# Gate-loop attention: PSUM buffer used to turn branch-b query heads, and the Vector engine's order of bias/top and divide steps

A Trainium2 kernel in raw Bass, reviewed for correctness before it was run.

## The reference

~~~python
import math
import jax, jax.numpy as jnp
from jax import lax
import numpy as np
D_MODEL = 2048
BATCH = 1
SEQ = 256
DEPTH = 1
CHUNK = 64
HEAD_DIM = 64
N_HEADS_A = 16
N_KV_A = 4
GROUP_A = N_HEADS_A // N_KV_A
WINDOW = 128
WINDOW_CHUNKS = WINDOW // CHUNK
N_HEADS_B = 16
IDX_HEADS = 16
IDX_DIM = 64
TOPK = 256
QBLOCK = 128
NUM_BUCKETS = 32
MAX_DISTANCE = 128
FFN_DIM = 5504
EPS = 1e-6
Q_A_W = N_HEADS_A * HEAD_DIM
KV_A_W = N_KV_A * HEAD_DIM
Q_B_W = N_HEADS_B * HEAD_DIM
KV_B_W = HEAD_DIM
QI_W = IDX_HEADS * IDX_DIM
KI_W = IDX_DIM
WI_W = IDX_HEADS
IN_SIZES = (Q_A_W, KV_A_W, KV_A_W, Q_B_W, KV_B_W, KV_B_W, QI_W, KI_W, WI_W, D_MODEL, D_MODEL)
IN_COLS = sum(IN_SIZES)
SPLIT_POINTS = tuple(int(v) for v in np.cumsum(IN_SIZES)[:-1])
kernel_name = "hybrid_swa_sink_dsa_macaron_block"
def rms_norm(x, g):
    xf = x.astype(jnp.float32)
    y = xf * lax.rsqrt(jnp.mean(xf * xf, axis=-1, keepdims=True) + EPS)
    return (y * g.astype(jnp.float32)).astype(x.dtype)
def swiglu(h, w1, w3, w2):
    return (jax.nn.silu(h @ w1) * (h @ w3)) @ w2
def t5_bucket(rel):
    half = NUM_BUCKETS // 2
    max_exact = half // 2
    n = jnp.abs(rel)
    nf = jnp.maximum(n, 1).astype(jnp.float32)
    large = max_exact + (jnp.log(nf / max_exact) / math.log(MAX_DISTANCE / max_exact)
                         * (half - max_exact)).astype(jnp.int32)
    large = jnp.minimum(large, half - 1)
    return jnp.where(rel > 0, half, 0) + jnp.where(n < max_exact, n, large)
def _shift_chunks(t, j):
    if j == 0:
        return t
    pad = [(0, 0), (j, 0)] + [(0, 0)] * (t.ndim - 2)
    return jnp.pad(t, pad)[:, :t.shape[1]]
def window_attention(q, k, v, q_gain, k_gain, sinks, bias_tab):
    B, S = q.shape[0], q.shape[1]
    n_c = S // CHUNK
    w = WINDOW_CHUNKS * CHUNK
    q = rms_norm(q, q_gain).astype(jnp.float32).reshape(B, n_c, CHUNK, N_KV_A, GROUP_A, HEAD_DIM)
    k = rms_norm(k, k_gain).astype(jnp.float32).reshape(B, n_c, CHUNK, N_KV_A, HEAD_DIM)
    v = v.astype(jnp.float32).reshape(B, n_c, CHUNK, N_KV_A, HEAD_DIM)
    kw = jnp.concatenate([_shift_chunks(k, j) for j in range(WINDOW_CHUNKS - 1, -1, -1)], axis=2)
    vw = jnp.concatenate([_shift_chunks(v, j) for j in range(WINDOW_CHUNKS - 1, -1, -1)], axis=2)
    logits = jnp.einsum('bcqkgd,bcskd->bckgqs', q, kw) * (HEAD_DIM ** -0.5)
    qpos = jnp.arange(CHUNK)
    kpos = jnp.arange(w) - (WINDOW_CHUNKS - 1) * CHUNK
    bias = bias_tab.astype(jnp.float32)[t5_bucket(kpos[None, :] - qpos[:, None])]
    bias = bias.transpose(2, 0, 1).reshape(N_KV_A, GROUP_A, CHUNK, w)
    logits = logits + bias[None, None]
    valid = (jnp.arange(n_c)[:, None] * CHUNK + kpos[None, :]) >= 0
    logits = jnp.where(valid[None, :, None, None, None, :], logits, -jnp.inf)
    sink = sinks.astype(jnp.float32).reshape(N_KV_A, GROUP_A)[None, None, :, :, None, None]
    m = jnp.maximum(jnp.max(logits, axis=-1, keepdims=True), sink)
    p = jnp.exp(logits - m)
    denom = jnp.sum(p, axis=-1, keepdims=True) + jnp.exp(sink - m)
    out = jnp.einsum('bckgqs,bcskd->bcqkgd', p / denom, vw)
    return out.reshape(B, S, N_HEADS_A * HEAD_DIM)
def sparse_attention(q, k, v, qi, ki, wi, q_gain, k_gain, bias_tab):
    B, S = q.shape[0], q.shape[1]
    n_q = S // QBLOCK
    top = min(TOPK, S // 4)
    q = rms_norm(q, q_gain).astype(jnp.float32)
    k = rms_norm(k, k_gain).astype(jnp.float32)
    v = v.astype(jnp.float32)
    ki = ki.astype(jnp.float32)
    wi = wi.astype(jnp.float32) * (IDX_HEADS ** -0.5) * (IDX_DIM ** -0.5)
    tab = bias_tab.astype(jnp.float32)
    kchunk = jnp.arange(S) // CHUNK
    gather = jax.vmap(lambda t, i: t[i])
    def to_blocks(t):
        return t.reshape((B, n_q, QBLOCK) + t.shape[2:]).swapaxes(0, 1)
    def one_block(args):
        qb, qib, wib, blk = args
        tpos = blk * QBLOCK + jnp.arange(QBLOCK)
        tchunk = tpos // CHUNK
        adm = kchunk[None, :] <= tchunk[:, None]
        s_h = jax.nn.relu(jnp.einsum('bqhd,bsd->bqhs', qib.astype(jnp.float32), ki))
        score = jnp.einsum('bqhs,bqh->bqs', s_h, wib)
        score = jnp.where(adm[None], score, -jnp.inf)
        _, sel = lax.top_k(score, top)
        ok = (sel // CHUNK) <= tchunk[None, :, None]
        kg = gather(k, sel)
        vg = gather(v, sel)
        logits = jnp.einsum('bqhd,bqkd->bqhk', qb, kg) * (HEAD_DIM ** -0.5)
        bias = tab[t5_bucket(sel - tpos[None, :, None])]
        logits = logits + bias.transpose(0, 1, 3, 2)
        logits = jnp.where(ok[:, :, None, :], logits, -jnp.inf)
        p = jax.nn.softmax(logits, axis=-1)
        out = jnp.einsum('bqhk,bqkd->bqhd', p, vg)
        return out.reshape(B, QBLOCK, N_HEADS_B * HEAD_DIM)
    outs = lax.map(one_block, (to_blocks(q), to_blocks(qi), to_blocks(wi),
                               jnp.arange(n_q, dtype=jnp.int32)))
    return outs.swapaxes(0, 1).reshape(B, S, N_HEADS_B * HEAD_DIM)
def setup_inputs(seed: int = 0) -> dict:
    key = jax.random.key(seed)
    ks = jax.random.split(key, 24)
    f32 = jnp.float32
    def w(k, shape, fan_in):
        return jax.random.normal(k, shape, f32) * (fan_in ** -0.5)
    def gain(k, shape):
        return 1.0 + 0.1 * jax.random.normal(k, shape, f32)
    L = DEPTH
    return {
        "x": jax.random.normal(ks[0], (BATCH, SEQ, D_MODEL), f32),
        "norm_ffn1": gain(ks[1], (L, D_MODEL)),
        "w1_ffn1": w(ks[2], (L, D_MODEL, FFN_DIM), D_MODEL),
        "w3_ffn1": w(ks[3], (L, D_MODEL, FFN_DIM), D_MODEL),
        "w2_ffn1": w(ks[4], (L, FFN_DIM, D_MODEL), FFN_DIM),
        "norm_mix": gain(ks[5], (L, D_MODEL)),
        "w_in": w(ks[6], (L, D_MODEL, IN_COLS), D_MODEL),
        "q_norm_a": gain(ks[7], (L, HEAD_DIM)),
        "k_norm_a": gain(ks[8], (L, HEAD_DIM)),
        "sinks_a": 0.5 * jax.random.normal(ks[9], (L, N_HEADS_A), f32),
        "q_norm_b": gain(ks[10], (L, HEAD_DIM)),
        "k_norm_b": gain(ks[11], (L, HEAD_DIM)),
        "rel_bias": 0.5 * jax.random.normal(ks[12], (NUM_BUCKETS, N_HEADS_A + N_HEADS_B), f32),
        "w_branch_a": w(ks[13], (L, Q_A_W, D_MODEL), Q_A_W),
        "w_branch_b": w(ks[14], (L, Q_B_W, D_MODEL), Q_B_W),
        "w_out": w(ks[15], (L, D_MODEL, D_MODEL), D_MODEL),
        "norm_ffn2": gain(ks[16], (L, D_MODEL)),
        "w1_ffn2": w(ks[17], (L, D_MODEL, FFN_DIM), D_MODEL),
        "w3_ffn2": w(ks[18], (L, D_MODEL, FFN_DIM), D_MODEL),
        "w2_ffn2": w(ks[19], (L, FFN_DIM, D_MODEL), FFN_DIM),
    }
def reference(x, norm_ffn1, w1_ffn1, w3_ffn1, w2_ffn1, norm_mix, w_in, q_norm_a, k_norm_a,
              sinks_a, q_norm_b, k_norm_b, rel_bias, w_branch_a, w_branch_b, w_out,
              norm_ffn2, w1_ffn2, w3_ffn2, w2_ffn2):
    B, S = x.shape[0], x.shape[1]
    bias_a = rel_bias[:, :N_HEADS_A]
    bias_b = rel_bias[:, N_HEADS_A:]
    for l in range(DEPTH):
        h = rms_norm(x, norm_ffn1[l])
        x = x + 0.5 * swiglu(h, w1_ffn1[l], w3_ffn1[l], w2_ffn1[l])
        h = rms_norm(x, norm_mix[l])
        proj = h @ w_in[l]
        qa, ka, va, qb, kb, vb, qi, ki, wi, ga, gb = jnp.split(proj, SPLIT_POINTS, axis=-1)
        ya = window_attention(qa.reshape(B, S, N_HEADS_A, HEAD_DIM),
                              ka.reshape(B, S, N_KV_A, HEAD_DIM),
                              va.reshape(B, S, N_KV_A, HEAD_DIM),
                              q_norm_a[l], k_norm_a[l], sinks_a[l], bias_a).astype(x.dtype)
        yb = sparse_attention(qb.reshape(B, S, N_HEADS_B, HEAD_DIM), kb, vb,
                              qi.reshape(B, S, IDX_HEADS, IDX_DIM), ki, wi,
                              q_norm_b[l], k_norm_b[l], bias_b).astype(x.dtype)
        merged = (jax.nn.sigmoid(ga) * (ya @ w_branch_a[l])
                  + jax.nn.sigmoid(gb) * (yb @ w_branch_b[l]))
        x = x + merged @ w_out[l]
        h = rms_norm(x, norm_ffn2[l])
        x = x + 0.5 * swiglu(h, w1_ffn2[l], w3_ffn2[l], w2_ffn2[l])
    return x
_drawn_inputs = setup_inputs
def setup_inputs(seed=0):
    import zlib
    import numpy as np
    out = dict(_drawn_inputs(seed))
    spreads = {}
    factors = {'q_norm_a': 6.531, 'k_norm_a': 7.277, 'sinks_a': 8.0, 'q_norm_b': 4.942, 'k_norm_b': 5.361}
    for name, (base, spread) in spreads.items():
        noise = np.random.default_rng([zlib.crc32(name.encode()), seed]).standard_normal(out[name].shape)
        drawn = base * np.exp(spread * noise) if base else spread * noise
        out[name] = __import__('jax').numpy.asarray(drawn.astype(out[name].dtype))
    for name, factor in factors.items():
        out[name] = (out[name] * factor).astype(out[name].dtype)
    return out
~~~

## The kernel before

This version passed the check below.

Parts that the change does not touch are left out, as marked.

~~~python
import concourse.bass as bass
from concourse import mybir
from contextlib import ExitStack
def macaron_block(nc, t, out):
    f32 = mybir.dt.float32
    f32r = mybir.dt.float32r
    ALU = mybir.AluOpType
    ACT = mybir.ActivationFunctionType
    AX = mybir.AxisListType
    P = 128
    S, D = t["x"].shape
    F = t["w1_ffn1"].shape[1]
    M = S // P
    N = 512
    KD = D // P
    KF = F // P
    XN = D // N
    FN = F // N
    TAIL = F - FN * N
    PAIR = 2
    RING = 4
    EPS = 1e-6
    HD = 64
    HEADS, KV, GROUP = 16, 4, 4
    IDX = 16
    TOPK = 64
    QA, KA, VA, QB, KB, VB, QI, KI, WI, GATES = 0, 1024, 1280, 1536, 2560, 2624, 2688, 3712, 3776, 3792
    HEAD_COLS = [KB, KB + 2 * N, KB + N]
    SHORT = GATES - HEAD_COLS[1]
    IN_CHUNKS = 8 + 2 * XN
    IN_UNITS = KD // PAIR
    MASKED = -1e30
    TAKEN = -3e38
    REL = 384
    JOBS = [("a", 0), ("a", 1), ("b", 0), ("b", 1)]
    FIRST_JOB = 3
    FIRST_HEAD = 3
    PER_GATE_STEPS = 25
    UP_UNITS = 2 * KD // PAIR
    DOWN_UNITS = (KF + 1) // PAIR
    UP1 = 0
    DOWN1 = UP1 + (FN + 1) * UP_UNITS
    IN = DOWN1 + XN * DOWN_UNITS
    BRANCH = IN + IN_CHUNKS * IN_UNITS
    OUT = BRANCH + XN * IN_UNITS
    UP2 = OUT + XN * IN_UNITS
    DOWN2 = UP2 + (FN + 1) * UP_UNITS
    ALL_UNITS = DOWN2 + XN * DOWN_UNITS
# ... lines 49 to 51 left out
    TURN_IN = TURN_DOWN1 + XN
    TURN_BRANCH = TURN_IN + XN
    TURN_OUT = TURN_BRANCH + XN
    DIRECT = 3
# ... lines 56 to 59 left out
    with ExitStack() as ctx:
        def sb(name, shape, dt=f32):
            return ctx.enter_context(nc.sbuf_tensor(name, shape, dt))
        def pb(name, shape):
            return ctx.enter_context(nc.psum_tensor(name, shape, f32))
        def sem(name):
            return ctx.enter_context(nc.semaphore(name))
# ... lines 67 to 82 left out
        mask_b = sb("mask_b", [P, S])
        gains = sb("gains", [P, 4])
        sinks = sb("sinks", [P, HEADS])
        head_sq = sb("head_sq", [P, M * 10])
# ... lines 87 to 96 left out
        G_BYTES = (KF + 1) * S * 4
        MIXER = 2 * KD * S * 4
        TEMPS = MIXER + M * 2 * D * 4
# ... lines 100 to 111 left out
        qt_a = at("qt_a", [P, 2, S], TEMPS + 5120)
        qt_b = at("qt_b", [P, 2, S], TEMPS + 7168)
        kt_a = at("kt_a", [P, S], TEMPS + 9216)
        kt_b = at("kt_b", [P, S], TEMPS + 10240)
# ... lines 116 to 129 left out
        bias_dram = nc.dram_tensor("bias_dram", (P, 2 * HEADS, S), f32, kind="Internal").ap()
        line_dram = nc.dram_tensor("line_dram", (32, REL), f32, kind="Internal").ap()
        pair_a = pb("pair_a", [P, M, N])
        pair_b = pb("pair_b", [P, M, N])
        turn = pb("turn", [P, N // P, S])
        att = pb("att", [P, M * N])
        turn_flat = turn[:].rearrange("p b n -> p (b n)")
        att_turn = att[:].rearrange("p (b n) -> p b n", b=N // P)
        raw_landed = [sem(f"raw_landed{i}") for i in range(RING)]
        high_ready = sem("high_ready")
# ... lines 140 to 182 left out
        gains_ready = sem("gains_ready")
        qk_ready = sem("qk_ready")
        logits_made = sem("logits_made")
        logits_biased = sem("logits_biased")
        top_ready = sem("top_ready")
        probs_ready = sem("probs_ready")
        probs_turned = sem("probs_turned")
        probs_t_ready = sem("probs_t_ready")
        values_made = sem("values_made")
        y_ready = sem("y_ready")
        merged_a = sem("merged_a")
        block = ctx.enter_context(nc.Block())
# ... lines 195 to 260 left out
        def _(act):
            def weights_high(base, c, per, u, k=PAIR, first=False):
                slot, filled = place(base, c, per, u)
                act.wait_ge(raw_landed[slot], filled * 16 + 16)
                if not first:
                    act.wait_ge(units_done, count(base, c, per, u) - RING)
                nc.scalar.activation(w_high[:, slot, 0:k], w_raw[:, slot, 0:k], ACT.Copy).then_inc(high_ready, 1)
            def settle():
                act.sem_inc(settled, 1)
            def part_high(dst, number, src=turn):
                act.wait_ge(turned, number + 1)
                settle()
                nc.scalar.activation(dst, src[:], ACT.Copy).then_inc(turned_high, 1)
            def square(n, number):
                act.wait_ge(x_ready, number + 1)
# ... lines 276 to 280 left out
            def silu_of_chunk(base, c, done, cols, turn0):
# ... lines 282 to 284 left out
                for m in range(M):
                    last = nc.scalar.activation(silu[:, m, 0:cols], pair_a[:, m, 0:cols], ACT.Silu,
                                                scale=rstd[:, m:m + 1])
                last.then_inc(silu_ready, 1)
            def ffn(up, down, turn_up, turn_down, done, x0, direct, final):
# ... lines 290 to 335 left out
            act.wait_ge(line_made, 1)
            nc.scalar.activation(line[:], att[0:32, 0:REL], ACT.Copy).then_inc(line_copied, 1)
            ffn(UP1, DOWN1, TURN_UP1, TURN_DOWN1, 1, 0, 0, False)
            def columns(s, cols, col, done):
                act.wait_ge(units_done, done)
                act.wait_ge(rstd_ready, 2)
                settle()
                pair = pair_b if s % 2 else pair_a
                for m in range(M):
                    last = nc.scalar.activation(proj[:, m, bass.ds(col, cols)], pair[:, m, 0:cols], ACT.Copy,
                                                scale=rstd[:, m:m + 1])
                last.then_inc(columns_out, 1)
            def gate_columns(s, col, done):
                act.wait_ge(units_done, done)
                settle()
                pair = pair_b if s % 2 else pair_a
                for m in range(M):
                    last = nc.scalar.activation(gates[:, m, bass.ds(col, N)], pair[:, m, :], ACT.Tanh,
                                                scale=rstd_half[:, m:m + 1])
                last.then_inc(columns_out, 1)
            for s in range(3):
                for b in range(2 if s == 0 else 0, IN_UNITS):
                    weights_high(IN, 0, IN_UNITS, s * IN_UNITS + b + RING)
                    if s == 2 and b == 6:
                        act.wait_ge(gains_ready, 1)
                        act.wait_ge(heads_turned, 1)
                        nc.scalar.activation(kt_i[:], att[:, 0:S], ACT.Copy)
                        nc.scalar.activation(kt_b[:], att[:, N:N + S], ACT.Copy, scale=gains[:, 3:4]).then_inc(idx_keys_ready, 1)
                columns(s, SHORT if s == 1 else N, HEAD_COLS[s], IN + (s + 1) * IN_UNITS)
            act.sem_inc(idx_relu, 2)
            with act.Fori(0, 2) as j:
                for b in range(2 * IN_UNITS):
                    weights_high(IN + 3 * IN_UNITS, j, 2 * IN_UNITS, b + RING)
                    if b == FIRST_HEAD - 1:
                        act.wait_ge(idx_q_turned, j + 1)
                        nc.scalar.activation(qt_i, turn[:], ACT.Copy).then_inc(idx_q_ready, 1)
                    if FIRST_HEAD <= b < FIRST_HEAD + 8:
                        h = b - FIRST_HEAD
                        act.wait_ge(idx_logits, j * 8 + (h + 1))
                        act.wait_ge(idx_scored, j * 8 + (h + 1))
                        nc.scalar.activation(relu_sb[:, h % 2, :], att[:, (h % 2) * N:(h % 2) * N + REL],
                                             ACT.Relu).then_inc(idx_relu, 1)
                    if b % IN_UNITS == IN_UNITS - 1:
                        half = b // IN_UNITS
                        columns(3 + half, N, j * (2 * N) + half * N, j * (2 * IN_UNITS) + (IN + (4 + half) * IN_UNITS))
            for b in range(IN_UNITS):
                weights_high(IN, 0, IN_UNITS, 7 * IN_UNITS + b + RING)
            columns(7, N, 4 * N, IN + 8 * IN_UNITS)
            def exps(i, job, kind, m):
                k = S if m else P
                buf = job % 2
                act.wait_ge(top_ready, i * 4 + (job + 1))
                for r in range(GROUP):
                    last = nc.scalar.activation(logits[:, r * k:(r + 1) * k], logits[:, r * k:(r + 1) * k], ACT.Exp,
                                                bias=neg_top[:, buf, r:r + 1], accum_out=den[:, buf, r:r + 1])
                if kind == "a":
                    last = nc.scalar.activation(sink_exp[:, buf, :], sink_gap[:, buf, :], ACT.Exp)
                last.then_inc(probs_ready, 1)
            with act.Fori(0, XN) as i:
                for b in range(2 * IN_UNITS):
                    for job, (kind, m) in enumerate(JOBS):
                        if b == FIRST_JOB + 3 * job + 1:
                            exps(i, job, kind, m)
                    weights_high(IN + 8 * IN_UNITS, i, 2 * IN_UNITS, b + RING)
                    if b == FIRST_JOB - 1:
                        act.wait_ge(qk_a_turned, i + 1)
                        nc.scalar.activation(qt_a[:], turn[:, 0:2, :], ACT.Copy, scale=gains[:, 0:1])
                        nc.scalar.activation(kt_a[:], turn[:, 2, :], ACT.Copy, scale=gains[:, 1:2]).then_inc(qk_ready, 1)
                    if b == FIRST_JOB + 4:
                        act.wait_ge(heads_turned, i + 2)
                        nc.scalar.activation(qt_b[:], turn[:, 0:2, :], ACT.Copy, scale=gains[:, 2:3]).then_inc(qk_ready, 1)
                    for job, (kind, m) in enumerate(JOBS):
                        if b == FIRST_JOB + 3 * job + 2:
                            blocks = GROUP * (2 if m else 1)
                            act.wait_ge(probs_turned, i * 4 + (job + 2))
                            nc.scalar.activation(probs_t[:, 0:blocks * P], turn_flat[:, 0:blocks * P],
                                                 ACT.Copy).then_inc(probs_t_ready, 1)
                    if b % IN_UNITS == IN_UNITS - 1:
                        half = b // IN_UNITS
                        gate_columns(half, i * (2 * N) + half * N, i * (2 * IN_UNITS) + (IN + (9 + half) * IN_UNITS))
            for n in range(XN):
                for b in range(IN_UNITS):
                    if n == 0 and b == 0:
                        part_high(h_high[:, 0:4, :], TURN_BRANCH - 3, att_turn)
                        part_high(h_high[:, 4:8, :], TURN_BRANCH - 2)
                    weights_high(BRANCH, 0, IN_UNITS, n * IN_UNITS + b + RING)
                    if n == 0 and b in (1, 3):
                        block = {1: 2, 3: 3}[b]
                        part_high(h_high[:, 4 * block:4 * block + 4, :], TURN_BRANCH - 3 + block)
                    if n and b == 1:
                        part_high(m_high[:, 4 * (n - 1):4 * n, :], TURN_BRANCH + n)
            for n in range(XN):
                for b in range(IN_UNITS):
                    weights_high(OUT, 0, IN_UNITS, n * IN_UNITS + b + RING)
                    if b == 1:
                        dst = h_high[:, 4 * (n - 1):4 * n, :] if n else m_high[:, 4 * (XN - 1):4 * XN, :]
                        part_high(dst, TURN_OUT + n)
                square(n, XN + n)
            for b in range(2):
                weights_high(UP2, 0, IN_UNITS, b + RING)
            part_high(h_high[:, 4 * (XN - 1):4 * XN, :], TURN_UP2)
            ffn(UP2, DOWN2, TURN_UP2, TURN_DOWN2, 3, 2 * XN, DIRECT, True)
            act.wait_ge(out_done, 16 * XN)
        @block.vector
        def _(dve):
            class Steps:
                def __init__(self, base=0):
                    self.base, self.k = base, 0
                @property
                def n(self):
                    return self.base + self.k
                def issue(self, instruction):
                    self.k += 1
                    instruction.then_inc(small_done, 1)
                def wait_but(self, left):
                    dve.wait_ge(small_done, self.n - left)
                def step(self, instruction):
                    self.issue(instruction)
                    self.wait_but(0)
# ... lines 455 to 463 left out
            def weights_low(base, c, per, u, k=PAIR):
                slot, _ = place(base, c, per, u)
                dve.wait_ge(high_ready, count(base, c, per, u))
                nc.vector.tensor_tensor(w_low[:, slot, 0:k], w_raw[:, slot, 0:k], w_high[:, slot, 0:k].bitcast(f32),
                                        ALU.subtract).then_inc(low_ready, 1)
            def part_low(dst, high, number, src=turn):
                dve.wait_ge(turned_high, number + 1)
                nc.vector.tensor_tensor(dst, src[:], high.bitcast(f32), ALU.subtract).then_inc(turned_low, 1)
# ... lines 472 to 493 left out
            def gained(n, blocks_turned, gains_in):
# ... lines 495 to 503 left out
                last.then_inc(pending_ready, 1)
            def add_to_x(n, factor, done, pair, x_before, blocks_turned=0, gains_in=None):
                dve.wait_ge(units_done, done)
                for m in range(M):
                    x_part = x_sb[:, m, n * N:(n + 1) * N]
                    last = nc.vector.scalar_tensor_tensor(x_part, pair[:, m, :], factor, x_part, ALU.mult, ALU.add)
                last.then_inc(x_ready, 1)
                if gains_in is not None:
# ... lines 512 to 556 left out
            dve.sem_inc(idx_scored, 2)
            dve.sem_inc(logits_biased, 4)
            dve.sem_inc(y_ready, 1)
            after = small.n
            per = 8
# ... lines 562 to 579 left out
            small = Steps(after + 2 * per)
            def rounds_at(b):
                early = TOPK // 8 - (IN_UNITS - 2)
                return 2 if b < early else 1 if b < IN_UNITS - 2 else 0
            assert sum(rounds_at(b) for b in range(IN_UNITS)) == TOPK // 8
            for m in range(M):
                part = slice(0, P) if m == 0 else slice(P, REL)
                small.step(nc.vector.tensor_tensor(work[:, part], score[:, part], mask_b[:, P:S] if m == 0 else mask_b[:], ALU.add))
            for b in range(IN_UNITS):
                weights_low(IN, 0, IN_UNITS, 7 * IN_UNITS + b + RING)
                for _ in range(rounds_at(b)):
                    parts = (slice(0, P), slice(P, REL))
                    for m in range(M):
                        small.wait_but(1)
                        small.issue(nc.vector.max(best[:, m, :], work[:, parts[m]]))
                    for m in range(M):
                        small.wait_but(1)
                        small.issue(nc.vector.match_replace(work[:, parts[m]], best[:, m, :], work[:, parts[m]], TAKEN))
            small.wait_but(0)
            nc.vector.tensor_scalar(work[:], work[:], TAKEN, MASKED, ALU.not_equal, ALU.mult).then_inc(selected, 1)
            after = small.n
            per = PER_GATE_STEPS
            with dve.Fori(0, XN) as i:
                steps = Steps(i * per + after)
                def bias_and_top(job, kind, m):
                    k = S if m else P
                    buf = job % 2
                    lg = logits[:, 0:GROUP * k].rearrange("p (r k) -> p r k", k=k)
                    products = att[:].rearrange("p (odd n) -> p odd n", odd=2)[:, :, 0:2 * k].rearrange("p odd (r k) -> p odd r k", k=k)
                    if kind == "a":
                        bias = bias_a[:] if m else bias_a[:, :, P:S]
                        dve.wait_ge(bias_a_ready, i + 1)
                    else:
                        bias = bias_b[:] if m else bias_b0[:]
                        dve.wait_ge(bias_b_ready, i + 1)
                    dve.wait_ge(logits_made, i * 4 + (job + 1))
                    dve.wait_ge(probs_turned, i * 4 + (job + 1))
                    nc.vector.tensor_tensor(lg.rearrange("p (r odd) k -> p odd r k", odd=2), products,
                                            bias.rearrange("p (r odd) k -> p odd r k", odd=2), ALU.add).then_inc(logits_biased, 1)
                    dve.wait_ge(logits_biased, i * 4 + (job + 5))
                    steps.step(nc.vector.tensor_reduce(top_logit[:], lg, AX.X, ALU.max))
                    if kind == "a":
                        s4 = sinks[:, bass.ds(i * GROUP, GROUP)]
                        steps.step(nc.vector.tensor_tensor(top_logit[:], top_logit[:], s4, ALU.max))
                        nc.vector.tensor_tensor(sink_gap[:, buf, :], s4, top_logit[:], ALU.subtract)
                    nc.vector.tensor_scalar(neg_top[:, buf, :], top_logit[:], -1.0, None, ALU.mult).then_inc(top_ready, 1)
                def divide(job, kind, m):
                    buf = job % 2
                    dve.wait_ge(probs_ready, i * 4 + (job + 1))
                    if kind == "a":
                        steps.step(nc.vector.tensor_tensor(den_all[:], den[:, buf, :], sink_exp[:, buf, :], ALU.add))
                        steps.step(nc.vector.reciprocal(den_all[:], den_all[:]))
                    else:
                        steps.step(nc.vector.reciprocal(den_all[:], den[:, buf, :]))
                    dve.wait_ge(values_made, i * 4 + (job + 1))
                    dst = proj[:, m, bass.ds(i * (GROUP * HD) + (QA if kind == "a" else QB), GROUP * HD)]
                    nc.vector.tensor_tensor(dst.rearrange("p (r d) -> p r d", d=HD),
                                            turn_flat[:, 0:GROUP * HD].rearrange("p (r d) -> p r d", d=HD),
                                            den_all[:].unsqueeze(2).to_broadcast([P, GROUP, HD]), ALU.mult).then_inc(y_ready, 1)
                for b in range(2 * IN_UNITS):
                    if b == 0:
                        dve.wait_ge(heads_staged, i + 1)
                        head_norms(heads[:], head_sq, head_var, head_rstd, 10, steps).then_inc(heads_normed, 1)
                    for job, (kind, m) in enumerate(JOBS):
                        if b == FIRST_JOB + 3 * job + 3:
                            divide(job, kind, m)
                        if b == FIRST_JOB + 3 * job:
                            bias_and_top(job, kind, m)
                    weights_low(IN + 8 * IN_UNITS, i, 2 * IN_UNITS, b + RING)
            assert steps.k == PER_GATE_STEPS, steps.k
            small = Steps(after + XN * steps.k)
            def merge_a(n):
                dve.wait_ge(units_done, BRANCH + n * IN_UNITS + IN_UNITS // 2)
                for m in range(M):
                    last = nc.vector.scalar_tensor_tensor(silu[:, m, :], gates[:, m, n * N:(n + 1) * N], 1.0,
                                                          pair_a[:, m, :], ALU.add, ALU.mult)
                last.then_inc(merged_a, 1)
            def merge_b(n):
                dve.wait_ge(units_done, BRANCH + (n + 1) * IN_UNITS)
                dve.wait_ge(turned, TURN_BRANCH + n + 1)
                for m in range(M):
                    last = nc.vector.scalar_tensor_tensor(pending[:, m, :], gates[:, m, D + n * N:D + (n + 1) * N], 1.0,
                                                          pair_b[:, m, :], ALU.add, ALU.mult)
                small.step(last)
                dve.wait_ge(merged_a, n + 2)
                nc.vector.tensor_tensor(pending[:], pending[:], silu[:], ALU.add).then_inc(pending_ready, 1)
            dve.sem_inc(merged_a, 1)
            for n in range(XN):
                for b in range(IN_UNITS):
                    if n == 0 and b == 0:
                        part_low(h_low[:, 0:4, :], h_high[:, 0:4, :], TURN_BRANCH - 3, att_turn)
                        part_low(h_low[:, 4:8, :], h_high[:, 4:8, :], TURN_BRANCH - 2)
                    weights_low(BRANCH, 0, IN_UNITS, n * IN_UNITS + b + RING)
                    if n == 0 and b in (1, 3):
                        block = {1: 2, 3: 3}[b]
                        part_low(h_low[:, 4 * block:4 * block + 4, :], h_high[:, 4 * block:4 * block + 4, :],
                                 TURN_BRANCH - 3 + block)
                    if n and b == 1:
                        part_low(m_low[:, 4 * (n - 1):4 * n, :], m_high[:, 4 * (n - 1):4 * n, :], TURN_BRANCH + n)
                    if b == IN_UNITS // 2 - 1:
                        merge_a(n)
                merge_b(n)
            for n in range(XN):
                for b in range(IN_UNITS):
                    weights_low(OUT, 0, IN_UNITS, n * IN_UNITS + b + RING)
                    if b == 1:
                        lo, hi, k = (h_low, h_high, n - 1) if n else (m_low, m_high, XN - 1)
                        part_low(lo[:, 4 * k:4 * k + 4, :], hi[:, 4 * k:4 * k + 4, :], TURN_OUT + n)
                add_to_x(n, 0.5, OUT + (n + 1) * IN_UNITS, pair_b if n % 2 else pair_a, XN + n, TURN_OUT + 1 + n, 3)
            norm_factor(3)
            for b in range(2):
                weights_low(UP2, 0, IN_UNITS, b + RING)
            part_low(h_low[:, 4 * (XN - 1):4 * XN, :], h_high[:, 4 * (XN - 1):4 * XN, :], TURN_UP2)
            ffn(UP2, DOWN2, TURN_UP2, TURN_DOWN2, FN + 1, True)
        @block.gpsimd
        def _(pool):
# ... lines 696 to 706 left out
            const(sinks[:], t["sinks_a"].partition_broadcast(P))
            for g, name in enumerate(("q_norm_a", "k_norm_a", "q_norm_b", "k_norm_b")):
                for twice in range(2):
                    const(gains[twice * HD:(twice + 1) * HD, g:g + 1], t[name].rearrange("(d o) -> d o", o=1))
            pool.wait_ge(consts_in, 16 * 11)
            for g in (0, 2):
                last = nc.gpsimd.tensor_scalar(gains[:, g:g + 1], gains[:, g:g + 1], float(HD) ** -0.5, None, ALU.mult)
            last.then_inc(gains_ready, 1)
            pool.wait_ge(line_copied, 1)
# ... lines 716 to 744 left out
            with pool.Fori(0, XN) as i:
                head = pool.snap(i * GROUP)
                head_b = pool.snap(i * GROUP + HEADS)
                pool.wait_ge(logits_biased, i * 4 + 2)
                load_bias(bias_a, head, bias_in_a)
                pool.wait_ge(heads_turned, i + 1)
# ... lines 751 to 760 left out
                nc.gpsimd.tensor_tensor(bias_a[:], bias_a[:], over_heads(mask_a[:]), ALU.add).then_inc(bias_a_ready, 1)
                pool.wait_ge(logits_biased, i * 4 + 4)
                load_bias(bias_b, head_b, bias_in_b)
                pool.wait_ge(bias_in_b, i * 16 + 16)
# ... lines 765 to 767 left out
                nc.gpsimd.tensor_tensor(bias_b[:], bias_b[:], over_heads(work[:, P:REL]), ALU.add).then_inc(bias_b_ready, 1)
            pool.wait_ge(y_ready, 4 * XN + 1)
            nc.gpsimd.tensor_copy(pending[:], proj[:, :, QB + N:QB + 2 * N]).then_inc(pending_ready, 1)
            pool.wait_ge(heads_normed, XN)
            load_gain("norm_ffn2")
        @block.tensor
        def _(pe):
            def turn_pending(number, wait_free=True, direct=0):
# ... lines 776 to 778 left out
                for k in range(N // P):
                    for m in range(M):
                        last = nc.tensor.transpose(turn[:, k, m * P:(m + 1) * P], pending[:, m, k * P:(k + 1) * P], ident[:])
                last.then_inc(turned, 1)
            def product(pair, high, low, k, slot, j, lo, first, last_k):
                for m in range(M):
                    for i, (a, w) in enumerate(((high, w_high), (high, w_low), (low, w_high))):
                        last = nc.tensor.matmul(pair[:, m, 0:N - lo], a[:, k, m * P:(m + 1) * P], w[:, slot, j, lo:N],
                                                start=first and i == 0, stop=last_k and i == 2)
                return last
            def unit(base, c, per, u, pair, high, low, k0, kn, lo, first, last_k):
                slot, _ = place(base, 0, per, u)
                pe.wait_ge(low_ready, count(base, c, per, u))
                for j in range(kn):
                    last = product(pair, high, low, k0 + j, slot, j, lo, first and j == 0, last_k and j == kn - 1)
                last.then_inc(units_done, 1)
            def up_chunk(base, c, lo, silus, turn0, direct=0, first=False):
# ... lines 796 to 843 left out
            def in_chunk(s, base, c, per, u0, columns_read, cols=N, after_unit=lambda b: None):
                if columns_read is not None:
                    pe.wait_ge(columns_out, columns_read)
                for u in range(IN_UNITS):
# ... lines 848 to 851 left out
                    after_unit(u)
            def turn_block(dst, src):
                return nc.tensor.transpose(dst, src, ident[:])
            pe.wait_ge(turned_low, TURN_IN)
            def turn_index_keys(b):
                if b == 6:
                    pe.wait_ge(idx_keys_normed, 1)
                    for m in range(M):
                        turn_block(att[:, m * P:(m + 1) * P], heads[:, m, 0:2, :].rearrange("p h d -> p (h d)"))
                        last = turn_block(att[:, N + m * P:N + (m + 1) * P], heads[:, m, 2:4, :].rearrange("p h d -> p (h d)"))
                    last.then_inc(heads_turned, 1)
            in_chunk(0, IN, 0, IN_UNITS, 0, None, after_unit=lambda b: turn_pending(TURN_IN) if b == 1 else None)
            in_chunk(1, IN, 0, IN_UNITS, IN_UNITS, None, SHORT)
            in_chunk(2, IN, 0, IN_UNITS, 2 * IN_UNITS, 1, after_unit=turn_index_keys)
            with pe.Fori(0, 2) as j:
                def index_stage(b):
                    if b == FIRST_HEAD - 1:
                        pe.wait_ge(idx_staged, j + 2)
                        for k in range(4):
                            for m in range(M):
                                last = turn_block(turn[:, k, m * P:(m + 1) * P], pending[:, m, k * P:(k + 1) * P])
                        last.then_inc(idx_q_turned, 1)
                    if FIRST_HEAD <= b < FIRST_HEAD + 8:
# ... lines 875 to 887 left out
            pe.sem_inc(probs_turned, 1)
            with pe.Fori(0, XN) as i:
                def make_logits(job, kind, m):
                    k = S if m else P
                    qt, kt = (qt_a, kt_a) if kind == "a" else (qt_b, kt_b)
                    pe.wait_ge(qk_ready, i * 2 + (1 if kind == "a" else 2))
                    pe.wait_ge(logits_biased, i * 4 + (job + 4))
                    for r in range(GROUP):
                        rows = slice((r % 2) * HD, (r % 2) * HD + HD)
                        col = (r % 2) * N + (r // 2) * k
                        last = nc.tensor.matmul(att[:, col:col + k], qt[rows, r // 2, m * P:(m + 1) * P],
                                                kt[rows, 0:k], start=True, stop=True)
                    last.then_inc(logits_made, 1)
                def turn_probs(job, kind, m):
                    tiles = 2 if m else 1
                    pe.wait_ge(probs_ready, i * 4 + (job + 1))
                    for blk in range(GROUP * tiles):
                        last = turn_block(turn_flat[:, blk * P:(blk + 1) * P], logits[:, blk * P:(blk + 1) * P])
                    last.then_inc(probs_turned, 1)
                def make_values(job, kind, m):
                    tiles = 2 if m else 1
                    pe.wait_ge(probs_t_ready, i * 4 + (job + 1))
                    for r in range(GROUP):
                        for k in range(tiles):
                            v = proj[:, k, bass.ds(i * HD + VA, HD)] if kind == "a" else proj[:, k, VB:VB + HD]
                            blk = r * tiles + k
                            last = nc.tensor.matmul(turn_flat[:, r * HD:(r + 1) * HD], probs_t[:, blk * P:(blk + 1) * P], v,
                                                    start=k == 0, stop=k == tiles - 1)
                    last.then_inc(values_made, 1)
                def attention_stage(b):
                    if b == FIRST_JOB - 1:
                        pe.wait_ge(heads_normed, i + 1)
                        pe.wait_ge(y_ready, i * 4 + 1)
                        for pair in range(3):
                            for m in range(M):
                                last = turn_block(turn[:, pair, m * P:(m + 1) * P],
                                                  heads[:, m, 2 * pair:2 * pair + 2, :].rearrange("p h d -> p (h d)"))
                        last.then_inc(qk_a_turned, 1)
                    for job, (kind, m) in enumerate(JOBS):
                        if b == FIRST_JOB + 3 * job + 2:
                            pe.wait_ge(y_ready, i * 4 + (job + 1))
                            pe.wait_ge(qk_ready, i * 2 + (2 if job else 1))
                            turn_probs(job, kind, m)
                        if b == FIRST_JOB + 3 * job + 3:
                            make_values(job, kind, m)
                        if b == FIRST_JOB + 3 * job:
                            make_logits(job, kind, m)
                    if b == FIRST_JOB + 4:
                        pe.wait_ge(y_ready, i * 4 + 2)
                        for pair in range(3, 5):
                            for m in range(M):
                                last = turn_block(turn[:, pair - 3, m * P:(m + 1) * P],
                                                  heads[:, m, 2 * pair:2 * pair + 2, :].rearrange("p h d -> p (h d)"))
                        last.then_inc(heads_turned, 1)
                for half in range(2):
                    in_chunk(half, IN + 8 * IN_UNITS, i, 2 * IN_UNITS, half * IN_UNITS, i * 2 + (half + 7),
                             after_unit=lambda b, half=half: attention_stage(half * IN_UNITS + b))
            def branch_chunk(n, turns):
                pe.wait_ge(merged_a, n + 1)
                for u in range(IN_UNITS):
                    half = IN_UNITS // 2
                    if isinstance(n, int):
                        pe.wait_ge(turned_low, TURN_BRANCH - 3 + u // 2 + 1)
                    unit(BRANCH, n, IN_UNITS, u, pair_a if u < half else pair_b, h_high, h_low,
                         u * PAIR, PAIR, 0, u % half == 0, u % half == half - 1)
                    turns(u)
            def turn_y(block):
                dst = turn
                if block == 0:
                    dst = att_turn
                    pe.wait_ge(logits_biased, 4 * XN + 4)
                    pe.wait_ge(y_ready, 4 * XN - 1)
                elif block == 1:
                    pe.wait_ge(y_ready, 4 * XN + 1)
                else:
                    pe.wait_ge(turned_low, TURN_BRANCH - 3 + block)
                col = (QA, QA + N, QB)[block]
                for k in range(N // P):
                    for m in range(M):
                        last = turn_block(dst[:, k, m * P:(m + 1) * P], proj[:, m, col + k * P:col + (k + 1) * P])
                last.then_inc(turned, 1)
            def first_turns(u):
                if u == 1:
                    turn_y(2)
                if u == 3:
                    turn_pending(TURN_BRANCH, direct=DIRECT)
            turn_y(0)
            turn_y(1)
            pe.wait_ge(columns_out, IN_CHUNKS)
            branch_chunk(0, first_turns)
            with pe.Fori(1, XN) as n:
                branch_chunk(n, lambda u: turn_pending(n + TURN_BRANCH, direct=DIRECT) if u == 1 else None)
            with pe.Fori(0, XN // 2) as n:
                for half in range(2):
                    for u in range(IN_UNITS):
                        if u == 0:
                            pe.wait_ge(turned_low, TURN_OUT)
                        if u == 6:
                            pe.wait_ge(turned_low, TURN_OUT + 1)
                        unit(OUT, n, 2 * IN_UNITS, half * IN_UNITS + u, pair_b if half else pair_a, m_high, m_low,
# ... lines 988 to 996 left out
def kernel(x, norm_ffn1, w1_ffn1, w3_ffn1, w2_ffn1, norm_mix, w_in, q_norm_a, k_norm_a,
# ... lines 998 to 1002 left out
    REL = 384
# ... lines 1004 to 1021 left out
    for name, a in given.items():
        a = np.ascontiguousarray(a)
        arrays["in_" + name] = a
        t[name] = nc.dram_tensor("in_" + name, a.shape, mybir.dt.from_np(a.dtype), kind="ExternalInput").ap()
    out = nc.dram_tensor("out", x.shape[1:], mybir.dt.float32, kind="ExternalOutput").ap()
# ... lines 1027 to 1030 left out
~~~

## The change

The change moves the transposes of the branch-b query heads out of `turn` and into the first bank of `att`, which is idle between the job 1 and job 2 logits. The TensorE then no longer waits for the job 0 division before turning those heads. On the Vector engine, `bias_and_top` of the next job now runs before `divide` of the previous one, so that ScalarE gets the next job's maxima sooner. A self-wait on `y_ready` protects the single `den_all` buffer under the new order.

~~~diff
--- before.py
+++ after.py
@@ -402,9 +402,9 @@
                         nc.scalar.activation(qt_a[:], turn[:, 0:2, :], ACT.Copy, scale=gains[:, 0:1])
                         nc.scalar.activation(kt_a[:], turn[:, 2, :], ACT.Copy, scale=gains[:, 1:2]).then_inc(qk_ready, 1)
                     if b == FIRST_JOB + 4:
                         act.wait_ge(heads_turned, i + 2)
-                        nc.scalar.activation(qt_b[:], turn[:, 0:2, :], ACT.Copy, scale=gains[:, 2:3]).then_inc(qk_ready, 1)
+                        nc.scalar.activation(qt_b[:], att_turn[:, 0:2, :], ACT.Copy, scale=gains[:, 2:3]).then_inc(qk_ready, 1)
                     for job, (kind, m) in enumerate(JOBS):
                         if b == FIRST_JOB + 3 * job + 2:
                             blocks = GROUP * (2 if m else 1)
                             act.wait_ge(probs_turned, i * 4 + (job + 2))
@@ -624,8 +624,9 @@
                         nc.vector.tensor_tensor(sink_gap[:, buf, :], s4, top_logit[:], ALU.subtract)
                     nc.vector.tensor_scalar(neg_top[:, buf, :], top_logit[:], -1.0, None, ALU.mult).then_inc(top_ready, 1)
                 def divide(job, kind, m):
                     buf = job % 2
+                    dve.wait_ge(y_ready, i * 4 + (job + 1))
                     dve.wait_ge(probs_ready, i * 4 + (job + 1))
                     if kind == "a":
                         steps.step(nc.vector.tensor_tensor(den_all[:], den[:, buf, :], sink_exp[:, buf, :], ALU.add))
                         steps.step(nc.vector.reciprocal(den_all[:], den_all[:]))
@@ -640,12 +641,13 @@
                     if b == 0:
                         dve.wait_ge(heads_staged, i + 1)
                         head_norms(heads[:], head_sq, head_var, head_rstd, 10, steps).then_inc(heads_normed, 1)
                     for job, (kind, m) in enumerate(JOBS):
+                        if b == FIRST_JOB + 3 * job:
+                            bias_and_top(job, kind, m)
+                    for job, (kind, m) in enumerate(JOBS):
                         if b == FIRST_JOB + 3 * job + 3:
                             divide(job, kind, m)
-                        if b == FIRST_JOB + 3 * job:
-                            bias_and_top(job, kind, m)
                     weights_low(IN + 8 * IN_UNITS, i, 2 * IN_UNITS, b + RING)
             assert steps.k == PER_GATE_STEPS, steps.k
             small = Steps(after + XN * steps.k)
             def merge_a(n):
@@ -932,12 +934,12 @@
                             make_values(job, kind, m)
                         if b == FIRST_JOB + 3 * job:
                             make_logits(job, kind, m)
                     if b == FIRST_JOB + 4:
-                        pe.wait_ge(y_ready, i * 4 + 2)
+                        pe.wait_ge(logits_biased, i * 4 + 6)
                         for pair in range(3, 5):
                             for m in range(M):
-                                last = turn_block(turn[:, pair - 3, m * P:(m + 1) * P],
+                                last = turn_block(att_turn[:, pair - 3, m * P:(m + 1) * P],
                                                   heads[:, m, 2 * pair:2 * pair + 2, :].rearrange("p h d -> p (h d)"))
                         last.then_inc(heads_turned, 1)
                 for half in range(2):
                     in_chunk(half, IN + 8 * IN_UNITS, i, 2 * IN_UNITS, half * IN_UNITS, i * 2 + (half + 7),
~~~

## The check

The check is the build for the chip, then a run in the instruction-level simulator with its race detector on. The run must end, and the outputs must be finite and agree with the reference within bounds. The ways it can end:

A. it passes
B. a data race: two accesses to the same memory (SBUF, PSUM or DRAM) that nothing orders, a PSUM bank conflict among them
C. a semaphore race: a wait that different increments can meet, or an increment or clear that is not ordered with a wait and can change what the wait sees
D. deadlock or hang: instructions wait on each other for ever, whether the build finds the cycle, the simulator stops, or the run times out
E. NaN or inf turns up in an output or on the way
F. wrong values: finite, but they differ from the reference by more than the check allows
G. a read of memory that was never written or still holds another tile's data, or an access out of bounds
H. the build refuses the kernel: no space, an operand or instruction that the hardware rules do not allow, or a check of the builder such as low-precision accumulation
I. the chip stops the program with an error

## The review, before the run

Geometry: `IN_UNITS` is 8, so b runs 0..15. Logits of jobs 0..3 fall at b = 3, 6, 9, 12. Exps come one step later, probability turns two, values and divide three. The head turn is at b = 7.

**`att` bank 0 (most at risk).** `att_turn[:, 0:2, :]` is columns 0..511, exactly one 2 KiB bank.
- Before the write, the bank holds job 1's even-head logits, read by VectorE in `bias_and_top(1)`.
- `logits_biased` starts at 4, so `pe.wait_ge(logits_biased, i * 4 + 6)` means jobs 0 and 1 of this trip have been read.
- ScalarE reads the bank after `heads_turned >= i + 2`. One increment came from `turn_index_keys` and one comes per trip, so this is the current trip's.
- The next writer is `make_logits(2)`. It waits for `qk_ready >= i * 2 + 2`, which is incremented by that ScalarE copy.
- VectorE next reads `att` only after `logits_made >= i * 4 + 3`.
- After the loop, `turn_y(0)` waits for `4 * XN + 4`, and TensorE has by then already waited on every `qk_ready`.

No two engines overlap in this bank.

**`turn`.** The dropped `y_ready >= i * 4 + 2` protected job 0's values. The next writer of `turn` is now `turn_probs(1)` at b = 8, and it has the same wait, `i * 4 + (job + 1)` with job 1. The turn at b = 2 still waits for all earlier divisions.

**Deadlock.** At b = 6 VectorE first waits for `logits_made >= i*4+2`.
- TensorE issues that after `make_values(0)`, which needs `probs_t_ready` from ScalarE at b = 5, and after `logits_biased >= i*4+5` from VectorE at b = 3. Neither needs `divide(0)`.
- TensorE at b = 7 needs VectorE's first half of b = 6. At b = 8 it needs `divide(0)`, whose inputs come from b = 6 or earlier.
- At b = 9 and b = 12 the same pattern holds: of the divides, `turn_probs(job)` needs only the previous `divide`, which has been issued by then.
- Weight units run `RING` = 4 ahead, so TensorE's unit 9 needs VectorE's b = 5.

**`den_all`.** After `divide(2)` at b = 12 there is no `bias_and_top` before `divide(3)` at b = 15, and `values_made` is waited on only after `den_all` is written. The new `dve.wait_ge(y_ready, i * 4 + (job + 1))` closes this. The count before `divide(job)` is 1 + 4i + job, exactly the threshold, so the wait cannot hang.

**Double-buffered `den`, `sink_exp`, `neg_top`, `sink_gap`.**
- `exps(2)` rewrites `den[0]` after `top_ready` of job 2. `divide(0)` read `den[0]` in a waited `steps.step` at b = 6, before `bias_and_top(2)` at b = 9.
- `bias_and_top(2)` rewrites `neg_top[0]` after `divide(0)` waited for `probs_ready` of job 0.
- `exps(3)` against `divide(1)`, and the next trip's `exps(0)` against `divide(2)`, hold in the same way.

**`top_logit` and `logits`.** `bias_and_top(1)` no longer follows `divide(0)`. It waits for `probs_turned >= i*4+2`, which implies exps 0 and hence `top_ready` of job 0. The old readers have finished.

**`heads`, `qt_b`, GPSIMD.**
- GPSIMD refills `heads` after `heads_turned >= i + 1`, which is still raised by the last head transpose.
- `qt_b` is rewritten after that transpose, which follows the previous trip's job 3 logits in TensorE order.
- GPSIMD's `logits_biased` waits protect the bias tiles only, so an earlier bias increment frees nothing that `divide` uses.
- The post-loop `y_ready` thresholds are unchanged.

**Semaphores.** VectorE alone increments `y_ready` and `logits_biased`, each first by one `sem_inc` before the loops and after that only on compute instructions, so no wait can be met by different increments.

**Shapes and numerics.** `att_turn[:, 0:2, :]` is [128, 2, 256], matching `qt_b`. The transposes and gain scaling are the same fp32 operations, and all 512 columns are written before being read. The step total is order-independent, so the `PER_GATE_STEPS` assertion still holds.

Least trusted place: the `att` hand-over at b = 7 to 9, which rests on `logits_biased`, `heads_turned` and `qk_ready`. The counts close it.

A 93%, B 3%, C 0.5%, D 1.5%, E 0.3%, F 1%, G 0.3%, H 0.3%, I 0.1%.

Forecast: A

## The result

The version passed the check.

## An earlier try

An earlier version of this change failed with a data race:

~~~text
RaceCondition: Single-core race (core 0)
WRITE(den_all) without proper synchronization with prior op READ(den_all) which is DVE instruction #558, but this WRITE is only synchronized with DVE instructions through #557.
Prior Instruction I-4411 : DVE TensorTensor out=[dt.float32@proj_51_set:R[DVE_tmp_4416][[7584, 128], [1, 256]]] in=[dt.float32@turn_set:[[1024, 128], [1, 256]], dt.float32@den_all_set:[[4, 128], [1, 4], [0, 64]]] op=AluOpType.mult  update:S[y_ready]++1
Current Instruction I-4431 : DVE Reciprocal wait:S[probs_ready]>=R[DVE_tmp_4392] out=[dt.float32@den_all_set:[[4, 128], [1, 4]]] in=[dt.float32@den_set+4:[[8, 128], [1, 4]]]  update:S[small_done]++1
~~~

From that version to this one:

~~~diff
--- before.py
+++ after.py
@@ -619,18 +619,19 @@
                     dve.wait_ge(logits_biased, i * 4 + (job + 5))
                     steps.step(nc.vector.tensor_reduce(top_logit[:], lg, AX.X, ALU.max))
                     if kind == "a":
                         s4 = sinks[:, bass.ds(i * GROUP, GROUP)]
                         steps.step(nc.vector.tensor_tensor(top_logit[:], top_logit[:], s4, ALU.max))
                         nc.vector.tensor_tensor(sink_gap[:, buf, :], s4, top_logit[:], ALU.subtract)
                     nc.vector.tensor_scalar(neg_top[:, buf, :], top_logit[:], -1.0, None, ALU.mult).then_inc(top_ready, 1)
                 def divide(job, kind, m):
                     buf = job % 2
+                    dve.wait_ge(y_ready, i * 4 + (job + 1))
                     dve.wait_ge(probs_ready, i * 4 + (job + 1))
                     if kind == "a":
                         steps.step(nc.vector.tensor_tensor(den_all[:], den[:, buf, :], sink_exp[:, buf, :], ALU.add))
                         steps.step(nc.vector.reciprocal(den_all[:], den_all[:]))
                     else:
                         steps.step(nc.vector.reciprocal(den_all[:], den[:, buf, :]))
                     dve.wait_ge(values_made, i * 4 + (job + 1))
                     dst = proj[:, m, bass.ds(i * (GROUP * HD) + (QA if kind == "a" else QB), GROUP * HD)]
                     nc.vector.tensor_tensor(dst.rearrange("p (r d) -> p r d", d=HD),
~~~

## Which parts matter

Each of these was run through the same check:

- the change without its part at lines 406 to 406 (from `nc.scalar.activation(qt_b[:], turn[:, 0:2, :], ACT.Copy, scale=gains[:`) of the kernel before: failed with a data race ("PsumBankConflict: PSUM bank conflict (core 0): DVE READ(turn) and the earlier Activation READ(turn) both use PSUM bank 4, partitions 0-31, and nothing orders them: the earlier instruction is Activation instruction #449 and engine DVE is only synchronized with Activation instructions through #441. Two engines may not access one 2048-byte PSUM bank within the same 32-partition quadrant at the same time, reads included and whether or not their bytes overlap (here partitions 0-127 on Activation and 0-127 on DVE): the bank is one single-ported RAM per partiti")
- the change without its part at lines 628 to 628 (from `dve.wait_ge(probs_ready, i * 4 + (job + 1))`) of the kernel before: failed with a data race ("RaceCondition: Single-core race (core 0) / WRITE(den_all) without proper synchronization with prior op READ(den_all) which is DVE instruction #558, but this WRITE is only synchronized with DVE instructions through #557. / Prior Instruction I-4411 : DVE TensorTensor out=[dt.float32@proj_51_set:R[DVE_tmp_4416][[7584, 128], [1, 256]]] in=[dt.float32@turn_set:[[1024, 128], [1, 256]], dt.float32@den_all_set:[[4, 128], [1, 4], [0, 64]]] op=AluOpType.mult  update:S[y_ready]++1")
- the change without its part at lines 936 to 939 (from `pe.wait_ge(y_ready, i * 4 + 2)`) of the kernel before: gave wrong values ("output 0 (1, 256, 2048): relative error 5.919e-01 (under 2e-2 is asked for); farthest at (0, 247, 1315): -0.6686238646507263 for 3.5562191009521484")

## Why

The version passed, so what remains is to say which lines keep it right. An earlier try and three runs with a part left out settle most of it.

**`den_all`, one buffer for all four jobs.** In the old order at b = 12, `divide(2)` came first and `bias_and_top(3)` followed. The waited step in `bias_and_top(3)` then stood between `divide(2)`'s last read of `den_all` and `divide(3)`'s write at b = 15. The new order puts `bias_and_top(3)` before `divide(2)`, so no waited step remains there. The other job pairs still have one: `bias_and_top(2)` lies between `divide(0)` and `divide(1)`, and `bias_and_top(3)` between `divide(1)` and `divide(2)`.

The earlier try failed in that gap. The current instruction is a `Reciprocal` whose input is `den_set+4`. Buffer 1 read directly by a reciprocal is the branch-b case with an odd job, so it is `divide(3)`. The prior instruction is the multiply that reads `den_all` and increments `y_ready`, so it is `divide(2)`'s.

The cure is `dve.wait_ge(y_ready, i * 4 + (job + 1))`. `y_ready` starts at 1, and before `divide(job)` on trip i exactly 1 + 4i + job increments have been issued. The wait therefore asks for every earlier divide and no later one, and it cannot hang. The run without this line gave the same race.

**Bank 0 of `att`.** `att_turn[:, 0:2, :]` is columns 0 to 511, one whole bank.
- It last held job 1's even-head logits. `pe.wait_ge(logits_biased, i * 4 + 6)` counts the initial 4, earlier trips' 4i, and jobs 0 and 1 of this trip.
- With `+ 5` the wait would add nothing to the one `make_logits(1)` already passed, and TensorE could overwrite logits that VectorE still reads. With `+ 7` TensorE would wait for job 2's bias, whose logits it issues later, at b = 9. Both slips are not run.
- The next writer, `make_logits(2)`, waits for `qk_ready` at `i * 2 + 2`, which the ScalarE copy of this bank raises.

**Both ends of the move must agree.**
- With ScalarE still reading `turn`, the run stopped with a bank conflict on bank 4 between a VectorE and a ScalarE read. By code order the VectorE read is `divide(0)`'s. `divide(1)`'s comes after `values_made` of job 1, which depends on a ScalarE copy issued after the `qt_b` copy. The dropped `y_ready` wait had ordered the first pair. The Trainium skill's page on PSUM counts two reads of one bank and quadrant as a collision.
- With TensorE still writing `turn` and the old `y_ready` wait kept, ScalarE read job 1's logits as query heads. That wait implies `divide(0)`, which VectorE issues after `bias_and_top(1)`, so nothing raced. The values were finite and wrong, with relative error 5.919e-01.

**`turn` after the move.** It is next written by `turn_probs(1)`, which waits for `y_ready` at `i * 4 + 2`. That is the same guard the removed line gave.

**Progress.** At b = 6 VectorE waits for job 1's logits before `divide(0)`. TensorE issues those logits after `make_values(0)`, which needs nothing from `divide(0)`. The passing run confirms that this ends.

The evidence does not settle whether the swap of the two VectorE loops is needed: no run leaves it out alone. No timing is shown.

## On a chip

The simulator pass leaves speed on a chip open, since no timing is shown. It also leaves open whether the missing `den_all` wait would have corrupted data there. The Trainium skill's page on VectorE measures stale same-engine reads after a write with no semaphore, but gives no such measurement for one instruction's write after an earlier instruction's read.

## The review in hindsight

The forecast was right. The deciding step was the `den_all` paragraph: "After `divide(2)` at b = 12 there is no `bias_and_top` before `divide(3)` at b = 15". It found the only job pair that the reordering exposes. It then counted `y_ready` as 1 + 4i + job against the threshold. The earlier try's race falls between the same two divisions.

The `att` paragraph traced both directions of the hand-over, `logits_biased` before the write and `qk_ready` before the next write. The `turn` paragraph found the guard that replaces the dropped wait. Two of the runs with a part left out bear on these places: one gave a bank conflict on `turn`, the other wrong values from `att`.

One statement rests on less than it suggests. "GPSIMD refills `heads` after `heads_turned >= i + 1`" gives as fact a refill that stands in lines left out above; only the wait is printed. The passing run does not contradict it.

## What to carry to other kernels

When two steps on one engine are swapped, list the tiles of both steps, the single-buffered ones first. For each pair of successive uses of one buffer, check that a wait which implies the last read has finished still stands before the next write, the last pair of a trip and the pair across trips included. An ordering may have come only from a wait inside the step that was moved away. When a PSUM result moves to another buffer, change the writer, the reader and the guard together, and check the old buffer's bank as well, reads against reads included.
